# A change to a kernel

A Trainium2 kernel in Tile for eight cores. Each change is traced through the code before it is run; then its result is given, and at the end why.

## The inputs

From the reference program:

~~~python
D_MODEL = 1024
BATCH = 1
SEQ = 512
DEPTH = 1
PLE_DIM = 256
EPS = 1e-6
GLA_HEADS = 4
GLA_DK = D_MODEL // 2 // GLA_HEADS
GLA_DV = D_MODEL // GLA_HEADS
GLA_RANK = 16
GLA_TAU = 16.0
GLA_CHUNK = 64
GLA_QK_W = GLA_HEADS * GLA_DK
GLA_V_W = GLA_HEADS * GLA_DV
ATT_GROUPS = ((128, 1), (512, 4), (2048, 16))
ATT_HEADS_PER_GROUP = 4
ATT_HEAD_DIM = 128
N_ATT_GROUPS = len(ATT_GROUPS)
N_ATT_HEADS = N_ATT_GROUPS * ATT_HEADS_PER_GROUP
ATT_W = ATT_HEADS_PER_GROUP * ATT_HEAD_DIM
ATT_BLOCK = 128
REL_BUCKETS = 32
REL_MAX_DIST = 2048
D_FF = 4 * D_MODEL
NEG_INF = -1e30
SPLIT_SIZES = (GLA_QK_W, GLA_QK_W, GLA_V_W, GLA_V_W, GLA_RANK,
               N_ATT_GROUPS * 3 * ATT_W, 2 * D_MODEL)
IN_COLS = sum(SPLIT_SIZES)
kernel_name = "hybrid_gla_dilated_attn_gated_block"
_drawn_inputs = setup_float32
def setup_float32(seed: int = 0) -> dict:
    key = jax.random.key(0)
    ks = jax.random.split(key, 20)
    def nrm(k, shape, scale):
        return jax.random.normal(k, shape, jnp.float32) * scale
    return {
        "x": nrm(ks[0], (BATCH, SEQ, D_MODEL), 1.0),
        "p": nrm(ks[1], (DEPTH, BATCH, SEQ, PLE_DIM), 1.0),
        "ln1": 1.0 + nrm(ks[2], (DEPTH, D_MODEL), 0.02),
        "w_in": nrm(ks[3], (DEPTH, D_MODEL, IN_COLS), D_MODEL ** -0.5),
        "w_a2": nrm(ks[4], (DEPTH, GLA_RANK, GLA_QK_W), GLA_RANK ** -0.5),
        "b_a": nrm(ks[5], (DEPTH, GLA_QK_W), 0.1),
        "gla_gn": 1.0 + nrm(ks[6], (DEPTH, GLA_V_W), 0.02),
        "w_o_gla": nrm(ks[7], (DEPTH, GLA_V_W, D_MODEL), GLA_V_W ** -0.5),
        "w_o_attn": nrm(ks[8], (DEPTH, ATT_W, D_MODEL), ATT_W ** -0.5),
        "w_out": nrm(ks[9], (DEPTH, D_MODEL, D_MODEL), D_MODEL ** -0.5),
        "ln2": 1.0 + nrm(ks[10], (DEPTH, D_MODEL), 0.02),
        "w_mlp1": nrm(ks[11], (DEPTH, D_MODEL, D_FF), D_MODEL ** -0.5),
        "w_mlp2": nrm(ks[12], (DEPTH, D_FF, D_MODEL), D_FF ** -0.5),
        "ln3": 1.0 + nrm(ks[13], (DEPTH, D_MODEL), 0.02),
        "w_pp": nrm(ks[14], (DEPTH, PLE_DIM, D_MODEL), PLE_DIM ** -0.5),
        "w_pg": nrm(ks[15], (DEPTH, D_MODEL, D_MODEL), D_MODEL ** -0.5),
        "rel_bias": nrm(ks[16], (REL_BUCKETS, N_ATT_HEADS), 0.5),
        "ln_f": 1.0 + nrm(ks[17], (D_MODEL,), 0.02),
    }
def setup_float32(seed=0):
    import zlib
    import numpy as np
    out = dict(_drawn_inputs(seed))
    spreads = {}
    factors = {'ln1': 4.029,
     'b_a': 3.896,
     'gla_gn': 8.0,
     'ln2': 12.282,
     'ln3': 200.0,
     'ln_f': 23.689,
     'rel_bias': 2.988,
     'p': 8.0,
     'w_pp': 8.0,
     'w_pg': 8.0}
    for name, (base, spread) in spreads.items():
        noise = np.random.default_rng([zlib.crc32(name.encode()), seed]).standard_normal(out[name].shape)
        drawn = base * np.exp(spread * noise) if base else spread * noise
        out[name] = __import__('jax').numpy.asarray(drawn.astype(out[name].dtype))
    for name, factor in factors.items():
        out[name] = (out[name] * factor).astype(out[name].dtype)
    return out
def setup_inputs():
    return {k: jnp.asarray(v).astype(jnp.bfloat16) for k, v in setup_float32(0).items()}
~~~

## The kernel

This version passes the check below.

~~~python
from contextlib import ExitStack
import numpy as np
import ml_dtypes
from concourse import mybir, bass
BF = mybir.dt.bfloat16
F32 = mybir.dt.float32
AF = mybir.ActivationFunctionType
ALU = mybir.AluOpType
AX = mybir.AxisListType
EPS = 1e-6
NEG = -1e30
GROUPS = [list(range(8))]
def input_shard_spec():
    c = ("core_a", "core_b", "hbm")
    return {"w_mlp1": (None, None, c), "w_mlp2": (None, c, None)}
def _bucket(n):
    max_exact = 16
    nf = np.maximum(n, 1).astype(np.float32)
    large = max_exact + (np.log(nf / max_exact) / np.log(2048 / max_exact) * 16).astype(np.int32)
    large = np.minimum(large, 31)
    return np.where(n < max_exact, n, large).astype(np.int32)
def _bf(a):
    return np.asarray(a, dtype=np.float32).astype(ml_dtypes.bfloat16)
def _onehot_table():
    oh = np.zeros((33, 3, 384), np.float32)
    m = np.arange(384)
    delta = 255 - m
    for g in range(3):
        if g == 0:
            ok = (delta >= 0) & (delta <= 128)
            dist = np.maximum(delta, 0)
        elif g == 1:
            ok = (delta >= 0) & (delta <= 128)
            dist = np.maximum(delta, 0) * 4
        else:
            ok = (delta >= 0) & (delta <= 127) & (delta % 4 == 0)
            dist = np.maximum(delta, 0) * 4
        b = _bucket(dist)
        for i in range(384):
            if ok[i]:
                oh[b[i], g, i] = 1.0
            else:
                oh[32, g, i] = NEG
    return oh.reshape(33, 3 * 384)
def _perms():
    pm = np.zeros((128, 5, 128), np.float32)
    for r in range(4):
        for mcol in range(128):
            i = mcol % 32
            pm[127 - (4 * i + r), r, mcol] = 1.0
    for mcol in range(128):
        pm[127 - mcol, 4, mcol] = 1.0
    return pm.reshape(128, 640)
def kernel(tc, ins, outs):
    nc = tc.nc
    pid = nc.partition_id()
    h = pid % 4
    c_id = nc.inline_tensor(_bf(np.eye(128, dtype=np.float32)))
    c_pm = nc.inline_tensor(_bf(_perms()))
    c_oh = nc.inline_tensor(_bf(_onehot_table()))
    cm = np.zeros((128, 64), np.float32)
    for a in range(128):
        cm[a, (a % 64):] = 1.0
    c_mask = nc.inline_tensor(_bf(cm))
    SPE = mybir.EngineType.SP
    with tc.sbuf_pool(name="sb", bufs=1) as sb, tc.sbuf_pool(name="wk", bufs=2) as wk, \
            tc.psum_pool(name="ps", bufs=8) as psp, tc.manual_schedule(engines={SPE, mybir.EngineType.Pool, mybir.EngineType.PE}):
        def bank(dt=F32, shape=(128, 512)):
            return psp.tile(list(shape), dt, name="bank", tag="bank")
        class Acc:
            def __init__(self):
                self.first = None
            def mm(self, out, lhsT, rhs, stop=True, **kw):
                i = nc.tensor.matmul(out, lhsT, rhs, start=self.first is None, stop=stop, skip_group_check=True, **kw)
                if self.first is None:
                    self.first = i
                else:
                    tc.add_manual_dep(i.ins, self.first.ins.name,
                                      mybir.DependencyInfo(mybir.DependencyClass.NoSync, mybir.DependencyReason.DATA),
                                      reason="bank start")
                return i
        def after(i, j):
            tc.add_manual_dep(i.ins, j.ins.name,
                              mybir.DependencyInfo(mybir.DependencyClass.NoSync, mybir.DependencyReason.DATA),
                              reason="order")
            return i
        pre_pool = ExitStack()
        pp = pre_pool.enter_context(tc.sbuf_pool(name="pre", bufs=1))
        xt = [pp.tile([128, 1024], BF, name=f"xt{T}") for T in range(4)]
        ident = sb.tile([128, 128], BF, name="ident")
        lnv = sb.tile([32, 128], BF, name="lnv")
        oh = pp.tile([33, 1152], BF, name="oh")
        tab = pp.tile([33, 12], BF, name="tab")
        nc.vector.memset(tab[:], 1.0)
        def load_x(T):
            nc.sync.dma_start(out=xt[T][:], in_=ins["x"][0, 128 * T:128 * T + 128, :])
        def load_ln(i, src):
            nc.sync.dma_start(out=lnv[8 * i:8 * i + 8, :], in_=src.rearrange("(k p) -> k p", p=128))
        load_x(0)
        nc.sync.dma_start(out=ident[:], in_=c_id[:])
        load_ln(0, ins["ln1"][0])
        load_x(1)
        nc.sync.dma_start(out=tab[0:32, :], in_=ins["rel_bias"][:, :])
        nc.sync.dma_start(out=oh[:], in_=c_oh[:])
        load_x(2)
        load_x(3)
        onesb = sb.tile([128, 128], BF, name="onesb")
        nc.vector.memset(onesb[:], 1.0)
        zz = sb.tile([128, 512], BF, name="zz")
        nc.vector.memset(zz[:], 0.0)
        eps = sb.tile([128, 1], F32, name="eps")
        nc.vector.memset(eps[:], EPS)
        ones32 = sb.tile([128, 128], F32, name="ones32")
        nc.vector.memset(ones32[:], 1.0)
        mhalf = sb.tile([128, 4], F32, name="mhalf")
        nc.vector.memset(mhalf[:], -0.5)
        sendO = sb.tile([128, 8, 2, 64], BF, name="sendO")
        sendG = sb.tile([128, 8, 4, 64], BF, name="sendG")
        def warm(n, width=512):
            wb = bank()
            for _ in range(n):
                nc.tensor.matmul(wb[:, 0:width], zz[:, 0:128], zz[:, 0:width], start=True, stop=True)
        tl0 = nc.scalar.preload_act_table_set("natural_log_exp_and_others")
        warm(6)
        ss = sb.tile([128, 4], F32, name="ss")
        rs = sb.tile([128, 4], F32, name="rs")
        hT = pp.tile([128, 8, 512], BF, name="hT")
        identf = sb.tile([128, 128], F32, name="identf")
        lnT = sb.tile([128, 32], F32, name="lnT")
        def square(T, eng):
            junk = pp.tile([128, 1024], BF, name="junk", bufs=2)
            if eng == 0:
                return nc.scalar.activation(out=junk[:], in_=xt[T][:], func=AF.Square, accum_out=ss[:, T:T + 1])
            else:
                return nc.vector.scalar_tensor_tensor(out=junk[:], in0=xt[T][:], scalar=1.0, in1=xt[T][:],
                                               op0=ALU.mult, op1=ALU.mult, accum_out=ss[:, T:T + 1])
        lnp = bank(BF, (128, 32))
        nc.tensor.transpose(lnp[:, 0:8], lnv[0:8, :], ident[0:8, 0:8])
        nc.vector.tensor_copy(out=lnT[:, 0:8], in_=lnp[:, 0:8])
        def half(hb):
            pts = [bank(BF, (128, 4, 256)), bank(BF, (128, 4, 256))]
            for Tl in range(2):
                T = 2 * hb + Tl
                for k in range(8):
                    nc.tensor.transpose(pts[k // 4][:, k % 4, 128 * Tl:128 * Tl + 128], xt[T][:, 128 * k:128 * k + 128], ident[:])
            nc.vector.tensor_tensor(out=hT[:, 0:4, 256 * hb:256 * hb + 256], in0=pts[0][:],
                                    in1=lnT[:, 0:4].unsqueeze(2).broadcast_to([128, 4, 256]), op=ALU.mult)
            for k in range(4):
                ev = nc.scalar.activation(out=hT[:, 4 + k, 256 * hb:256 * hb + 256], in_=pts[1][:, k], func=AF.Copy,
                                          scale=lnT[:, 4 + k:5 + k])
            return ev
        after(square(0, 0), tl0)
        square(1, 1)
        half(0)
        grow = pp.tile([12, 1152], BF, name="grow")
        scr = nc.dram_tensor("scr", [12, 1152], BF)
        sap = scr[:]
        gps = []
        for g in range(3):
            gp = bank(F32, (12, 384))
            nc.tensor.matmul(gp[:], tab[:], oh[:, 384 * g:384 * g + 384], start=True, stop=True)
            gps.append(gp)
        ev = half(1)
        warm(5)
        sqa, sqv = after(square(2, 0), ev), square(3, 1)
        after(nc.scalar.copy(out=grow[:, 0:384], in_=gps[0][:]), sqa)
        after(nc.vector.tensor_copy(out=grow[:, 384:768], in_=gps[1][:]), sqv)
        after(nc.vector.tensor_copy(out=grow[:, 768:1152], in_=gps[2][:]), sqv)
        nc.gpsimd.tensor_copy(out=identf[:], in_=ident[:])
        nc.scalar.activation(out=rs[:], in_=ss[:], func=AF.Ln, scale=1.0 / 1024, bias=eps[:])
        nc.scalar.activation(out=rs[:], in_=rs[:], func=AF.Exp, scale=-0.5)
        rsb = pp.tile([128, 512], F32, name="rsb")
        def spread(vals, name):
            bc = bank(F32, (128, 4, 128))
            for T in range(4):
                dg = wk.tile([128, 128], F32, name=name, tag="dg", bufs=4)
                nc.vector.tensor_scalar(out=dg[:], in0=identf[:], scalar1=vals[:, T:T + 1], scalar2=None, op0=ALU.mult)
                nc.tensor.matmul(bc[:, T], ones32[:], dg[:], start=True, stop=True)
            return bc
        def spread_rs():
            bc = spread(rs, "dgr")
            nc.vector.tensor_copy(out=rsb[:], in_=bc[:].rearrange("p a b -> p (a b)"))
        wi = ins["w_in"][0].rearrange("(k p) n -> p k n", p=128)
        def proj_d(w, c0, width=128):
            ps = bank()
            for k in range(8):
                nc.tensor.matmul(ps[0:width, :], w[:, k, c0:c0 + width], hT[:, k, :], start=k == 0, stop=k == 7)
            return ps
        with tc.If(pid < 4) as cmp:
            with tc.sbuf_pool(name="gla", bufs=1) as ab:
                wa = ab.tile([128, 8, 32], BF, name="wa")
                nc.gpsimd.memset(wa[:], 0.0)
                nc.sync.dma_start(out=wa[:, :, 0:16], in_=wi[:, :, 3072:3088])
                wq = ab.tile([128, 8, 128], BF, name="wq")
                nc.sync.dma_start(out=wq[:], in_=wi[:, :, bass.ds(h * 128, 128)])
                wa2 = ab.tile([128, 128], BF, name="wa2")
                nc.gpsimd.memset(wa2[:], 0.0)
                for j in range(4):
                    nc.sync.dma_start(out=wa2[32 * j:32 * j + 16, :], in_=ins["w_a2"][0][:, bass.ds(h * 128, 128)])
                wk_ = ab.tile([128, 8, 128], BF, name="wkk")
                nc.sync.dma_start(out=wk_[:], in_=wi[:, :, bass.ds(h * 128 + 512, 128)])
                ba = ab.tile([128, 1], BF, name="ba")
                nc.gpsimd.dma_start(out=ba[:], in_=ins["b_a"][0][bass.ds(h * 128, 128)].unsqueeze(1))
                cmask = ab.tile([128, 64], BF, name="cmask")
                nc.sync.dma_start(out=cmask[:], in_=c_mask[:])
                wv = ab.tile([128, 8, 256], BF, name="wv")
                nc.sync.dma_start(out=wv[:], in_=wi[:, :, bass.ds(h * 256 + 1024, 256)])
                wr = ab.tile([128, 8, 256], BF, name="wr")
                nc.sync.dma_start(out=wr[:], in_=wi[:, :, bass.ds(h * 256 + 2048, 256)])
                gn = ab.tile([128, 2], BF, name="gn")
                nc.gpsimd.dma_start(out=gn[:], in_=ins["gla_gn"][0][bass.ds(h * 256, 256)].rearrange("(s p) -> p s", p=128))
                wg = []
                for i in range(2):
                    t = ab.tile([128, 8, 256], BF, name=f"wg{i}")
                    nc.sync.dma_start(out=t[:], in_=wi[:, :, bass.ds(h * 512 + (7696 + 256 * i), 256)])
                    wg.append(t)
                baf = ab.tile([128, 1], F32, name="baf")
                nc.gpsimd.tensor_copy(out=baf[:], in_=ba[:])
                gnh = ab.tile([128, 2], F32, name="gnh")
                nc.gpsimd.tensor_scalar(out=gnh[:], in0=gn[:], scalar1=0.5, scalar2=1.0, op0=ALU.mult, op1=ALU.mult)
                seg = ab.tile([128, 512], F32, name="seg")
                nc.gpsimd.memset(seg[:], 1.0)
                nc.gpsimd.memset(seg[:, ::64], 0.0)
                ATs = ab.tile([128, 4, 128], BF, name="ATs")
                nc.gpsimd.memset(ATs[:], 0.0)
                koP = ab.tile([128, 2, 4, 128], BF, name="koP")
                nc.gpsimd.memset(koP[:], 0.0)
                psa = bank()
                for k in range(8):
                    j = k % 4
                    nc.tensor.matmul(psa[32 * j:32 * j + 32, :], wa[:, k], hT[:, k, :], start=k < 4, stop=k >= 4, tile_position=(0, 32 * j))
                psq = proj_d(wq, 0)
                spread_rs()
                haT = ab.tile([128, 512], BF, name="haT")
                nc.vector.tensor_tensor(out=haT[:], in0=psa[:], in1=rsb[:], op=ALU.mult)
                psk = proj_d(wk_, 0)
                zp = bank()
                nc.tensor.matmul(zp[:], wa2[:], haT[:], start=True, stop=True)
                t1 = ab.tile([128, 512], F32, name="t1")
                nc.scalar.activation(out=t1[:], in_=zp[:], func=AF.Abs, bias=baf[:])
                mn = ab.tile([128, 512], F32, name="mn")
                nc.vector.tensor_scalar(out=mn[:], in0=zp[:], scalar1=baf[:], scalar2=0.0, op0=ALU.add, op1=ALU.min)
                nc.scalar.activation(out=t1[:], in_=t1[:], func=AF.Exp, scale=-1.0)
                nc.scalar.activation(out=t1[:], in_=t1[:], func=AF.Ln, bias=1.0)
                qn = ab.tile([128, 512], F32, name="qn")
                nc.vector.scalar_tensor_tensor(out=qn[:], in0=psq[:], scalar=128 ** -0.5, in1=rsb[:], op0=ALU.mult, op1=ALU.mult)
                nc.vector.tensor_tensor(out=mn[:], in0=mn[:], in1=t1[:], op=ALU.subtract)
                B = ab.tile([128, 512], F32, name="B")
                nc.vector.tensor_tensor_scan(B[:], seg[:], mn[:], 0.0, ALU.mult, ALU.add)
                Bv = B[:].rearrange("p (n c) -> p n c", c=64)
                eb = ab.tile([128, 512], F32, name="eb")
                nc.scalar.activation(out=eb[:], in_=B[:], func=AF.Exp, scale=1.0 / 16)
                enb = ab.tile([128, 512], F32, name="enb")
                nc.scalar.activation(out=enb[:], in_=B[:], func=AF.Exp, scale=-1.0 / 16)
                eo = ab.tile([128, 512], F32, name="eo")
                nc.gpsimd.tensor_tensor(out=eo[:].rearrange("p (n c) -> p n c", c=64),
                                        in0=Bv[:, :, 63:64].broadcast_to([128, 8, 64]), in1=Bv, op=ALU.subtract)
                lexp = nc.scalar.activation(out=eo[:], in_=eo[:], func=AF.Exp, scale=1.0 / 16)
                ebv = eb[:].rearrange("p (n c) -> p n c", c=64)
                kn = ab.tile([128, 512], F32, name="kn")
                nc.vector.tensor_tensor(out=kn[:], in0=psk[:], in1=rsb[:], op=ALU.mult)
                qd = ab.tile([128, 512], BF, name="qd")
                nc.vector.tensor_tensor(out=qd[:], in0=qn[:], in1=eb[:], op=ALU.mult)
                kin = ab.tile([128, 512], BF, name="kin")
                nc.vector.tensor_tensor(out=kin[:], in0=kn[:], in1=enb[:], op=ALU.mult)
                kou = ab.tile([128, 512], BF, name="kou")
                nc.vector.tensor_tensor(out=kou[:], in0=kn[:], in1=eo[:], op=ALU.mult)
                v = ab.tile([128, 4, 256], BF, name="v")
                for T2 in range(2):
                    ps = bank(F32, (128, 2, 256))
                    acc = Acc()
                    for j in range(2):
                        T = 2 * T2 + j
                        for k in range(8):
                            acc.mm(ps[:, j], hT[:, k, 128 * T:128 * T + 128], wv[:, k, :], stop=k == 7)
                    for j in range(2):
                        T = 2 * T2 + j
                        nc.scalar.activation(out=v[:, T], in_=ps[:, j], func=AF.Copy, scale=rs[:, T:T + 1])
                def gate(i):
                    ps = proj_d(wg[i // 2], 128 * (i % 2))
                    gt = ab.tile([128, 512], F32, name="gt", bufs=2)
                    nc.vector.tensor_tensor(out=gt[:], in0=ps[:], in1=rsb[:], op=ALU.mult)
                    nc.scalar.activation(out=sendG[:, :, i, :], in_=gt[:].rearrange("p (r t) -> p r t", t=64), func=AF.Tanh, scale=0.5)
                sg = []
                def rproj(s):
                    ps = proj_d(wr, 128 * s)
                    rr = ab.tile([128, 512], F32, name=f"rr{s}")
                    nc.vector.tensor_tensor(out=rr[:], in0=ps[:], in1=rsb[:], op=ALU.mult)
                    th = ab.tile([128, 512], F32, name=f"th{s}")
                    after(nc.scalar.activation(out=th[:], in_=rr[:], func=AF.Tanh, scale=0.5), lexp)
                    t = ab.tile([128, 512], F32, name=f"sg{s}")
                    nc.vector.scalar_tensor_tensor(out=t[:], in0=th[:], scalar=1.0, in1=rr[:], op0=ALU.add, op1=ALU.mult)
                    sg.append(t)
                rproj(0)
                rproj(1)
                AT = bank(F32, (128, 4, 64))
                accs = [Acc(), Acc()]
                for n in range(8):
                    pr, T = n % 2, n // 2
                    accs[pr].mm(AT[64 * pr:64 * pr + 64, T], kin[:, 64 * n:64 * n + 64], qd[:, 64 * n:64 * n + 64])
                kop = bank(BF, (128, 4, 128))
                for T in range(4):
                    nc.tensor.transpose(kop[:, T], kou[:, 128 * T:128 * T + 128], ident[:])
                for pr in range(2):
                    q0 = 64 * pr
                    nc.vector.tensor_copy(out=koP[q0:q0 + 64, pr], in_=kop[q0:q0 + 64])
                for pr in range(2):
                    q0 = 64 * pr
                    nc.vector.tensor_tensor(out=ATs[q0:q0 + 64, :, q0:q0 + 64], in0=AT[q0:q0 + 64],
                                            in1=cmask[q0:q0 + 64].unsqueeze(1).broadcast_to([64, 4, 64]), op=ALU.mult)
                gate(0)
                Sf = None
                Sb = []
                for n in range(7):
                    pr, T = n % 2, n // 2
                    if n % 2 == 0:
                        up2 = bank(F32, (128, 2, 256))
                        acc = Acc()
                    up = up2[:, n % 2]
                    acc.mm(up, koP[:, pr, T], v[:, T])
                    s_new = ab.tile([128, 256], F32, name=f"S{n}")
                    if n == 0:
                        nc.vector.tensor_copy(out=s_new[:], in_=up)
                    else:
                        nc.vector.scalar_tensor_tensor(out=s_new[:], in0=Sf[:], scalar=ebv[:, n, 63:64], in1=up,
                                                       op0=ALU.mult, op1=ALU.add)
                    Sf = s_new
                    s_b = ab.tile([128, 256], BF, name=f"Sb{n}")
                    nc.gpsimd.tensor_copy(out=s_b[:], in_=s_new[:])
                    Sb.append(s_b)
                gate(1)
                oT = [bank(), bank()]
                accs = [Acc(), Acc()]
                for T in range(4):
                    for s in range(2):
                        accs[s].mm(oT[s][:, 128 * T:128 * T + 128], v[:, T, 128 * s:128 * s + 128], ATs[:, T])
                for n in range(1, 8):
                    for s in range(2):
                        accs[s].mm(oT[s][:, 64 * n:64 * n + 64], Sb[n - 1][:, 128 * s:128 * s + 128],
                                   qd[:, 64 * n:64 * n + 64])
                sq = []
                for s in range(2):
                    t = ab.tile([128, 512], BF, name=f"sq{s}")
                    nc.scalar.activation(out=t[:], in_=oT[s][:], func=AF.Square)
                    sq.append(t)
                o1 = []
                for s in range(2):
                    t = ab.tile([128, 512], F32, name=f"o1{s}")
                    nc.vector.scalar_tensor_tensor(out=t[:], in0=oT[s][:], scalar=gnh[:, s:s + 1], in1=sg[s][:], op0=ALU.mult, op1=ALU.mult)
                    o1.append(t)
                gate(2)
                sqp = bank(F32, (128, 4))
                acc = Acc()
                for T in range(4):
                    for s in range(2):
                        acc.mm(sqp[:, T:T + 1], sq[s][:, 128 * T:128 * T + 128], onesb[:, 0:1], stop=s == 1)
                ro = ab.tile([128, 4], F32, name="ro")
                nc.vector.tensor_scalar(out=ro[:], in0=sqp[:], scalar1=1.0 / 256, scalar2=EPS, op0=ALU.mult, op1=ALU.add)
                nc.gpsimd.tensor_tensor(out=ro[:], in0=ro[:], in1=mhalf[:], op=ALU.pow)
                bc = spread(ro, "dgo")
                for s in range(2):
                    nc.vector.tensor_tensor(out=sendO[:, :, s, :], in0=o1[s][:].rearrange("p (r t) -> p r t", t=64),
                                            in1=bc[:].rearrange("p a b -> p (a b)").rearrange("p (r t) -> p r t", t=64), op=ALU.mult)
                gate(3)
        with cmp.Else():
            with tc.sbuf_pool(name="att", bufs=1) as ab:
                wp = {}
                R = ab.tile([128, 512], BF, name="R")
                pm = ab.tile([128, 640], BF, name="pm")
                wv12 = ab.tile([128, 8, 2, 128], BF, name="wv12")
                order = [(0, 0), (0, 1), (1, 0), (1, 1), (2, 0), (2, 1), (0, 2), (1, 2), (2, 2)]
                for n_, (g, j) in enumerate(order):
                    src = wi[:, :, bass.ds(h * 128 + (3088 + g * 1536 + j * 512), 128)]
                    if j == 2 and g > 0:
                        nc.sync.dma_start(out=wv12[:, :, g - 1, :], in_=src)
                    else:
                        t = ab.tile([128, 8, 128], BF, name=f"w{g}{j}")
                        nc.sync.dma_start(out=t[:], in_=src)
                        wp[g, j] = t
                    if n_ == 3:
                        nc.sync.dma_start(out=scr[:], in_=grow[:])
                    if n_ == 3:
                        nc.sync.dma_start(out=pm[:], in_=c_pm[:])
                        for g in range(3):
                            wd = 256 if g == 0 else 128
                            c0 = 0 if g == 0 else 128 + 128 * g
                            nc.sync.dma_start(out=R[:, c0:c0 + wd],
                                              in_=bass.AP(tensor=sap.tensor, offset=h * 1152 + (g * 4 * 1152 + 384 * g + (128 if g else 0)),
                                                          ap=[[1, 128], [1, wd]]))
                nc.gpsimd.memset(sendO[:], 0.0)
                nc.gpsimd.memset(sendG[:], 0.0)
                negr = ab.tile([1, 128], BF, name="negr")
                nc.vector.memset(negr[:], NEG)
                ind0 = ab.tile([1, 128], BF, name="ind0")
                nc.vector.memset(ind0[:], 0.0)
                nc.vector.memset(ind0[:, 0:32], 1.0)
                qT, kT = {}, {}
                pre = {(0, j): proj_d(wp[0, j], 0) for j in range(2)}
                spread_rs()
                for g in range(3):
                    for j in range(2):
                        ps = pre[g, j] if (g, j) in pre else proj_d(wp[g, j], 0)
                        t = ab.tile([128, 512], BF, name=f"p{g}{j}")
                        if j == 0:
                            nc.vector.scalar_tensor_tensor(out=t[:], in0=ps[:], scalar=128 ** -0.5, in1=rsb[:], op0=ALU.mult, op1=ALU.mult)
                            qT[g] = t
                        else:
                            nc.vector.tensor_tensor(out=t[:], in0=ps[:], in1=rsb[:], op=ALU.mult)
                            kT[g] = t
                rsrp = bank(F32, (128, 4))
                for r in range(4):
                    nc.tensor.matmul(rsrp[:, r:r + 1], rsb[0:1, r::4], ones32[0:1, 0:1], start=True, stop=True)
                rsr = ab.tile([128, 4], F32, name="rsr")
                nc.vector.tensor_copy(out=rsr[:], in_=rsrp[:])
                PT = ab.tile([128, 4, 4, 128], BF, name="PT")
                negm = ab.tile([128, 4], F32, name="negm")
                Z = ab.tile([128, 4], F32, name="Z")
                Ps = []
                def scores(r):
                    S = bank()
                    accs = Acc()
                    accs.mm(S[:, 0:256], pm[:, 128 * r:128 + 128 * r], R[:, 0:256], stop=False)
                    accs.mm(S[:, 256:512], pm[:, 512:640], R[:, 256:512], stop=False)
                    accs.mm(S[:, 0:128], ind0[:], negr[:], stop=False)
                    for g in (1, 2):
                        c0 = 128 + 128 * g
                        accs.mm(S[:, c0:c0 + 128], qT[g][:, r::4], kT[g][:, r::4])
                    for b in range(4):
                        lq = qT[0][:, 128 * b + r:128 * b + 128:4]
                        k0 = max(0, 128 * (b - 1))
                        c0 = 128 if b == 0 else 0
                        accs.mm(S[32 * b:32 * b + 32, c0:256], lq, kT[0][:, k0:128 * b + 128],
                            tile_position=(0, 32 * b))
                    nc.vector.reduce_max(negm[:, r:r + 1], S[:], axis=AX.X, negate=True)
                    P = ab.tile([128, 512], BF, name="P", tag="P", bufs=4)
                    nc.scalar.activation(out=P[:], in_=S[:], func=AF.Exp, bias=negm[:, r:r + 1], accum_out=Z[:, r:r + 1])
                    Ps.append(P)
                def ptrans(r):
                    ptp = bank(BF, (128, 4, 128))
                    for c in range(4):
                        nc.tensor.transpose(ptp[:, c], Ps[r][:, 128 * c:128 * c + 128], ident[:])
                    if r % 2 == 0:
                        nc.vector.tensor_copy(out=PT[:, :, r, :], in_=ptp[:])
                    else:
                        nc.scalar.copy(out=PT[:, :, r, :], in_=ptp[:])
                V0 = ab.tile([128, 4, 128], BF, name="V0")
                V12 = ab.tile([128, 4, 2, 128], BF, name="V12")
                scores(0)
                scores(1)
                v0p = bank(F32, (128, 4, 128))
                acc = Acc()
                for T in range(4):
                    for k in range(8):
                        acc.mm(v0p[:, T], hT[:, k, 128 * T:128 * T + 128], wp[0, 2][:, k], stop=k == 7)
                nc.vector.tensor_tensor(out=V0[:], in0=v0p[:], in1=rs[:].unsqueeze(2).broadcast_to([128, 4, 128]), op=ALU.mult)
                scores(2)
                scores(3)
                ptrans(0)
                ptrans(1)
                rz = ab.tile([128, 4], F32, name="rz")
                for q in range(2):
                    vp = bank(F32, (128, 2, 256))
                    acc = Acc()
                    for j in range(2):
                        for k in range(8):
                            acc.mm(vp[:, j], hT[:, k, 2 * q + j::4], wv12[:, k].rearrange("p a b -> p (a b)"), stop=k == 7)
                    nc.vector.tensor_tensor(out=V12[:, 2 * q:2 * q + 2].rearrange("p j a b -> p j (a b)"), in0=vp[:],
                                            in1=rsr[:, 2 * q:2 * q + 2].unsqueeze(2).broadcast_to([128, 2, 256]), op=ALU.mult)
                    if q == 0:
                        ptrans(2)
                        ptrans(3)
                        nc.vector.reciprocal(rz[:], Z[:])
                rzp = spread(rz, "dgz")
                rzb = ab.tile([128, 4, 128], F32, name="rzb")
                nc.scalar.copy(out=rzb[:], in_=rzp[:])
                O = bank(F32, (128, 4, 128))
                acco = Acc()
                for b in range(4):
                    sl = slice(32 * b, 32 * b + 32)
                    if b > 0:
                        acco.mm(O[:, :, sl], V0[:, b - 1], PT[:, 0, :, sl], stop=False)
                    acco.mm(O[:, :, sl], V0[:, b], PT[:, 1, :, sl], stop=False)
                for r in range(4):
                    acco.mm(O[:, r], V12[:, r, 0], PT[:, 2, r], stop=False)
                    acco.mm(O[:, r], V12[:, r, 1], PT[:, 3, r], stop=True)
                for r in range(4):
                    nc.vector.tensor_tensor(out=sendO[:, :, 0, r::4], in0=O[:, r].rearrange("p (s i) -> p s i", s=8),
                                            in1=rzb[:, r].rearrange("p (s i) -> p s i", s=8), op=ALU.mult)
        def wtile(name, shape):
            return sb.tile(shape, BF, name=name)
        def load(t, src, a0, a1, step=2):
            for a in range(a0, a1, step):
                nc.sync.dma_start(out=t[:, a:a + step], in_=src[:, a:a + step])
        def rows(nm):
            return ins[nm][0].rearrange("(k p) n -> p k n", p=128)
        wog, woa, wout = wtile("wog", [128, 8, 1024]), wtile("woa", [128, 4, 1024]), wtile("wout", [128, 8, 1024])
        w1, w2 = wtile("w1", [128, 8, 512]), wtile("w2", [128, 4, 1024])
        wpg, wpp = wtile("wpg", [128, 8, 1024]), wtile("wpp", [128, 2, 1024])
        xo = sb.tile([64, 1024], BF, name="xo")
        po = sb.tile([64, 256], BF, name="po")
        nc.sync.dma_start(out=xo[:], in_=ins["x"][0][bass.ds(pid * 64, 64), :])
        nc.sync.dma_start(out=po[:], in_=ins["p"][0, 0][bass.ds(pid * 64, 64), :])
        load_ln(1, ins["ln2"][0])
        load_ln(2, ins["ln3"][0])
        load_ln(3, ins["ln_f"])
        load(woa, rows("w_o_attn"), 0, 4)
        load(wog, rows("w_o_gla"), 0, 8)
        load(wout, rows("w_out"), 0, 8)
        pre_pool.close()
        with tc.sbuf_pool(name="late", bufs=1, reuse_waits="tile") as lt:
            lnp2 = bank(BF, (128, 32))
            nc.tensor.transpose(lnp2[:], lnv[:], ident[0:32, 0:32])
            nc.vector.tensor_copy(out=lnT[:, 8:32], in_=lnp2[:, 8:32])
            ln2h = sb.tile([128, 8], F32, name="ln2h")
            nc.gpsimd.tensor_scalar(out=ln2h[:], in0=lnT[:, 8:16], scalar1=0.5, scalar2=1.0, op0=ALU.mult, op1=ALU.mult)
            xop = bank(BF, (128, 8, 64))
            for k in range(8):
                nc.tensor.transpose(xop[:, k], xo[:, 128 * k:128 * k + 128], ident[0:64, 0:64])
            xoT = lt.tile([128, 8, 64], BF, name="xoT")
            nc.vector.tensor_copy(out=xoT[:], in_=xop[:])
            xol = lt.tile([128, 8, 64], F32, name="xol")
            nc.gpsimd.tensor_tensor(out=xol[:], in0=xoT[:], in1=lnT[:, 8:16].unsqueeze(2).broadcast_to([128, 8, 64]), op=ALU.mult)
            pop = bank(BF, (128, 2, 64))
            for k in range(2):
                nc.tensor.transpose(pop[:, k], po[:, 128 * k:128 * k + 128], ident[0:64, 0:64])
            poT = lt.tile([128, 2, 64], BF, name="poT")
            nc.vector.tensor_copy(out=poT[:], in_=pop[:])
            recvG = lt.tile([128, 8, 4, 64], BF, name="recvG")
            recvO = lt.tile([128, 8, 2, 64], BF, name="recvO")
            with tc.collective(replica_groups=GROUPS, shared_outs=[recvG[:], recvO[:]], sems=2) as cc:
                n0 = cc.remote_dma_broadcast_einops(recvO[:], sendO[:], remote_sem=cc.sems[0], rearrange="R p S s t -> S p R s t")
                n1 = cc.remote_dma_broadcast_einops(recvG[:], sendG[:], remote_sem=cc.sems[1], rearrange="R p S s t -> S p R s t")
                warm(10)
                cc.wait_inc(cc.sems[0], n0, acquire=[recvO[:]])
                cc.wait_inc(cc.sems[1], n1, acquire=[recvG[:]])
            nc.vector.tensor_copy(out=w1[0:1, 0, 0:1], in_=recvO[0:1, 0, 0, 0:1])
            load(w1, rows("w_mlp1"), 0, 8, 4)
            load(wpg, rows("w_pg"), 0, 4)
            yg, ya = bank(F32, (128, 8, 64)), bank(F32, (128, 8, 64))
            mixT = lt.tile([128, 8, 64], BF, name="mixT")
            accg, acca = Acc(), Acc()
            rGv = recvG[:].rearrange("p r s t -> p (r s) t")
            for q in range(2):
                for m in range(4 * q, 4 * q + 4):
                    for k in range(4):
                        acca.mm(ya[:, m], woa[:, k, 128 * m:128 * m + 128], recvO[:, 4 + k, 0], stop=k == 3)
                for m in range(4 * q, 4 * q + 4):
                    for k in range(8):
                        accg.mm(yg[:, m], wog[:, k, 128 * m:128 * m + 128], recvO[:, k // 2, k % 2], stop=k == 7)
                sl = slice(4 * q, 4 * q + 4)
                tb = lt.tile([128, 4, 64], F32, name="tb", bufs=2)
                nc.vector.scalar_tensor_tensor(out=tb[:], in0=rGv[:, 8 + 4 * q:12 + 4 * q], scalar=1.0, in1=ya[:, sl], op0=ALU.add, op1=ALU.mult)
                ta = lt.tile([128, 4, 64], F32, name="ta", bufs=2)
                nc.vector.scalar_tensor_tensor(out=ta[:], in0=rGv[:, 4 * q:4 * q + 4], scalar=1.0, in1=yg[:, sl], op0=ALU.add, op1=ALU.mult)
                nc.vector.tensor_tensor(out=mixT[:, sl], in0=ta[:], in1=tb[:], op=ALU.add)
            x1T = lt.tile([128, 8, 64], F32, name="x1T")
            sendX, recvX = [], []
            for q in range(2):
                sendX.append(lt.tile([128, 4, 64], BF, name=f"sendX{q}"))
                recvX.append(lt.tile([128, 8, 4, 64], BF, name=f"recvX{q}"))
            x1p = [bank(F32, (128, 4, 64)), bank(F32, (128, 4, 64))]
            accx = [Acc(), Acc()]
            with tc.collective(replica_groups=GROUPS, shared_outs=[recvX[0][:], recvX[1][:]], sems=2) as cc:
                ni = []
                for kh in range(2):
                    for q in range(2):
                        for m in range(4):
                            mm = 4 * q + m
                            for k in range(4 * kh, 4 * kh + 4):
                                accx[q].mm(x1p[q][:, m], wout[:, k, 128 * mm:128 * mm + 128], mixT[:, k], stop=k == 7)
                        if kh == 1:
                            for m in range(4):
                                mm = 4 * q + m
                                nc.vector.scalar_tensor_tensor(out=sendX[q][:, m], in0=x1p[q][:, m], scalar=ln2h[:, mm:mm + 1],
                                                               in1=xol[:, mm], op0=ALU.mult, op1=ALU.add)
                            ni.append(cc.remote_dma_broadcast_einops(recvX[q][:], sendX[q][:], remote_sem=cc.sems[q], repeat="R p k t -> S p R k t"))
                for q in range(2):
                    sl = slice(4 * q, 4 * q + 4)
                    nc.vector.scalar_tensor_tensor(out=x1T[:, sl], in0=x1p[q][:], scalar=0.5, in1=xoT[:, sl], op0=ALU.mult, op1=ALU.add)
                for q in range(2):
                    cc.wait_inc(cc.sems[q], ni[q], acquire=[recvX[q][:]])
            nc.vector.tensor_copy(out=w2[0:1, 0, 0:1], in_=recvX[1][0:1, 0, 0, 0:1])
            load(w2, rows("w_mlp2"), 0, 4)
            load(wpg, rows("w_pg"), 4, 8)
            load(wpp, rows("w_pp"), 0, 2)
            warm(9)
            def mean_sq(sq, name):
                sp = bank(F32, (128, 64))
                for m in range(8):
                    nc.tensor.matmul(sp[:], onesb[:], sq[:, m], start=m == 0, stop=m == 7)
                return sp
            aT = lt.tile([128, 4, 512], BF, name="aT")
            zb = [bank() for _ in range(4)]
            for q in range(2):
                if q == 1:
                    sq1 = lt.tile([128, 8, 64], BF, name="sq1")
                    nc.scalar.activation(out=sq1[:], in_=x1T[:], func=AF.Square)
                    sp2 = mean_sq(sq1, "sp2")
                    r2 = lt.tile([128, 64], F32, name="r2")
                    nc.vector.tensor_scalar(out=r2[:], in0=sp2[:], scalar1=1.0 / 1024, scalar2=EPS, op0=ALU.mult, op1=ALU.add)
                    nc.vector.reciprocal(r2[:], r2[:])
                    r2l = lt.tile([128, 8, 64], F32, name="r2l")
                    x1l = lt.tile([128, 8, 64], F32, name="x1l")
                    ln3b = lnT[:, 16:24].unsqueeze(2).broadcast_to([128, 8, 64])
                    nc.gpsimd.tensor_tensor(out=r2l[:], in0=r2[:].unsqueeze(1).broadcast_to([128, 8, 64]), in1=ln3b, op=ALU.mult)
                    nc.gpsimd.tensor_tensor(out=x1l[:], in0=x1T[:], in1=ln3b, op=ALU.mult)
                for f in range(4):
                    for k in range(4):
                        nc.tensor.matmul(zb[f][:].rearrange("p (r t) -> p r t", t=64), w1[:, 4 * q + k, 128 * f:128 * f + 128],
                                         recvX[q][:, :, k, :], start=(q == 0 and k == 0), stop=(q == 1 and k == 3))
            for f in range(4):
                rl = lt.tile([128, 512], F32, name="rl", bufs=2)
                nc.scalar.activation(out=rl[:], in_=zb[f][:], func=AF.Relu)
                nc.vector.scalar_tensor_tensor(out=aT[:, f], in0=zb[f][:], scalar=0.0, in1=rl[:], op0=ALU.max, op1=ALU.mult)
            chunks = [(0, 4), (4, 6), (6, 8)]
            sendM = [lt.tile([128, 8, b - a, 64], BF, name=f"sendM{a}") for a, b in chunks]
            recvM = [lt.tile([128, 8, b - a, 64], BF, name=f"recvM{a}") for a, b in chunks]
            with tc.collective(replica_groups=GROUPS, shared_outs=[t[:] for t in recvM], sems=len(chunks)) as cc:
                ni = []
                mp = {}
                for c, (a, b) in enumerate(chunks):
                    if c == 0:
                        for m in range(4):
                            mp[m] = bank()
                        for f in range(4):
                            for m in range(4):
                                nc.tensor.matmul(mp[m][:], w2[:, f, 128 * m:128 * m + 128], aT[:, f], start=f == 0, stop=f == 3)
                    for m in range(a, b):
                        if m >= 4:
                            mp[m] = bank()
                            for f in range(4):
                                nc.tensor.matmul(mp[m][:], w2[:, f, 128 * m:128 * m + 128], aT[:, f], start=f == 0, stop=f == 3)
                        src = mp[m][:].rearrange("p (s t) -> p s t", t=64)
                        if m % 2 == 0:
                            nc.scalar.copy(out=sendM[c][:, :, m - a, :], in_=src)
                        else:
                            nc.vector.tensor_copy(out=sendM[c][:, :, m - a, :], in_=src)
                    ni.append(cc.remote_dma_broadcast_einops(recvM[c][:], sendM[c][:], remote_sem=cc.sems[c], rearrange="R p S m t -> S p R m t"))
                for c in range(len(chunks)):
                    cc.wait_inc(cc.sems[c], ni[c], acquire=[recvM[c][:]])
            ppp = bank(F32, (128, 8, 64))
            acc = Acc()
            for m in range(8):
                for k in range(2):
                    acc.mm(ppp[:, m], wpp[:, k, 128 * m:128 * m + 128], poT[:, k], stop=k == 1)
            pph = lt.tile([128, 8, 64], F32, name="pph")
            tl1 = after(nc.scalar.preload_act_table_set("natural_log_exp_and_others"),
                        nc.scalar.mul(out=pph[:], in_=ppp[:], mul=0.5))
            x2l = lt.tile([128, 8, 64], BF, name="x2l")
            x2 = lt.tile([128, 8, 64], F32, name="x2")
            U = [bank(F32, (128, 4, 64)), bank(F32, (128, 4, 64))]
            accu = [Acc(), Acc()]
            sq2 = lt.tile([128, 8, 64], BF, name="sq2")
            sp3 = bank(F32, (128, 64))
            sms = {}
            def total(c):
                a, b = chunks[c]
                sms[c] = bank(F32, (128, b - a, 64))
                for R_ in range(8):
                    nc.tensor.matmul(sms[c][:], ident[:], recvM[c][:, R_], start=R_ == 0, stop=R_ == 7)
            def residual(c):
                a, b = chunks[c]
                sm = sms[c]
                tl = lt.tile([128, b - a, 64], F32, name=f"tl{c}")
                nc.vector.tensor_tensor(out=tl[:], in0=sm[:], in1=r2l[:, a:b], op=ALU.mult)
                nc.vector.tensor_tensor(out=x2l[:, a:b], in0=tl[:], in1=x1l[:, a:b], op=ALU.add)
                tf = lt.tile([128, b - a, 64], F32, name=f"tf{c}")
                nc.vector.tensor_tensor(out=tf[:], in0=sm[:], in1=r2[:].unsqueeze(1).broadcast_to([128, b - a, 64]), op=ALU.mult)
                nc.vector.tensor_tensor(out=x2[:, a:b], in0=tf[:], in1=x1T[:, a:b], op=ALU.add)
                nc.scalar.activation(out=sq2[:, a:b], in_=x2[:, a:b], func=AF.Square)
            def gate_cols(c):
                a, b = chunks[c]
                for q in range(2):
                    for m in range(4):
                        mm = 4 * q + m
                        for k in range(a, b):
                            accu[q].mm(U[q][:, m], wpg[:, k, 128 * mm:128 * mm + 128], x2l[:, k], stop=k == 7)
            def sums(c):
                a, b = chunks[c]
                for m in range(a, b):
                    nc.tensor.matmul(sp3[:], onesb[:], sq2[:, m], start=m == 0, stop=m == 7)
            total(0)
            residual(0)
            total(1)
            residual(1)
            gate_cols(0)
            total(2)
            residual(2)
            sums(0)
            gate_cols(1)
            sums(1)
            gate_cols(2)
            sums(2)
            r3 = lt.tile([128, 64], F32, name="r3")
            after(nc.scalar.activation(out=r3[:], in_=sp3[:], func=AF.Ln, scale=1.0 / 1024, bias=eps[:]), tl1)
            tl2 = after(nc.scalar.preload_act_table_set("exp_and_others"),
                        nc.scalar.activation(out=r3[:], in_=r3[:], func=AF.Exp, scale=-0.5))
            x3 = lt.tile([128, 8, 64], F32, name="x3")
            x3l = lt.tile([128, 8, 64], BF, name="x3l")
            sq3 = lt.tile([128, 8, 64], BF, name="sq3")
            xk = [bank(BF, (64, 512)), bank(BF, (64, 512))]
            sp4 = bank(F32, (64, 1))
            ths = []
            for q in range(2):
                sl = slice(4 * q, 4 * q + 4)
                ug = lt.tile([128, 4, 64], F32, name="ug", bufs=2)
                nc.vector.tensor_tensor(out=ug[:], in0=U[q][:], in1=r3[:].unsqueeze(1).broadcast_to([128, 4, 64]), op=ALU.mult)
                th = lt.tile([128, 4, 64], F32, name="thf", bufs=2)
                tl3 = after(nc.scalar.activation(out=th[:], in_=ug[:], func=AF.Tanh, scale=0.5), tl2)
                ths.append(th)
            tl4 = after(nc.scalar.preload_act_table_set("natural_log_exp_and_others"), tl3)
            for q in range(2):
                sl = slice(4 * q, 4 * q + 4)
                gp = lt.tile([128, 4, 64], F32, name="gpf", bufs=2)
                nc.vector.scalar_tensor_tensor(out=gp[:], in0=ths[q][:], scalar=1.0, in1=pph[:, sl], op0=ALU.add, op1=ALU.mult)
                nc.vector.tensor_tensor(out=x3[:, sl], in0=gp[:], in1=x2[:, sl], op=ALU.add)
                nc.scalar.activation(out=sq3[:, sl], in_=x3[:, sl], func=AF.Square)
                nc.vector.tensor_tensor(out=x3l[:, sl], in0=x3[:, sl], in1=lnT[:, 24 + 4 * q:28 + 4 * q].unsqueeze(2).broadcast_to([128, 4, 64]), op=ALU.mult)
            for q in range(2):
                for m in range(4):
                    nc.tensor.transpose(xk[q][:, 128 * m:128 * m + 128], x3l[:, 4 * q + m], ident[:])
            for m in range(8):
                nc.tensor.matmul(sp4[:], sq3[:, m], onesb[:, 0:1], start=m == 0, stop=m == 7)
            rf = lt.tile([64, 1], F32, name="rf")
            after(nc.scalar.activation(out=rf[:], in_=sp4[:], func=AF.Ln, scale=1.0 / 1024, bias=eps[0:64]), tl4)
            nc.scalar.activation(out=rf[:], in_=rf[:], func=AF.Exp, scale=-0.5)
            sendF = [lt.tile([64, 512], BF, name=f"sendF{q}") for q in range(2)]
            fin = [lt.tile([64, 8, 512], BF, name=f"fin{q}") for q in range(2)]
            with tc.collective(replica_groups=GROUPS, shared_outs=[fin[0][:], fin[1][:]], sems=2) as cc:
                nc.vector.tensor_scalar(out=sendF[0][:], in0=xk[0][:], scalar1=rf[:], scalar2=None, op0=ALU.mult)
                nc.scalar.activation(out=sendF[1][:], in_=xk[1][:], func=AF.Copy, scale=rf[:])
                ni = []
                for q in range(2):
                    ni.append(cc.remote_dma_broadcast_einops(fin[q][:], sendF[q][:], remote_sem=cc.sems[q], repeat="R p c -> S p R c"))
                for q in range(2):
                    cc.wait_inc(cc.sems[q], ni[q], acquire=[fin[q][:]])
            for hf in range(2):
                nc.sync.dma_start(out=outs[0][0][:, 512 * hf:512 * hf + 512].rearrange("(r q) c -> q r c", q=64),
                                  in_=fin[hf][:])
~~~

## The check

Each version is built for the chip and then run in the instruction-level simulator with its race detector on. The run must end, and the outputs must be finite and agree with the reference within bounds. A version can fail by a data race, a semaphore race, a deadlock, NaN or inf, wrong values, a read of memory that it has not written, or a refusal by the build. The simulator fills memory that was never written with NaN and refuses most reads of bytes that still belong to an earlier tile. Tile gives a tile its slot at its first write; tiles of one tag take their slots in the order in which the code first writes them, while other ready work may be reordered; a deadlock over slots is found when the kernel is built. The race detector takes semaphore waits and drains, with what follows from them, as order. Queue order serves between TensorE's matmuls and transposes, except in the row-tile case below; on another engine it does not order a compute instruction's write after an earlier compute instruction's read, whatever the distance. It also counts as data races, when nothing orders them, two engines on one PSUM bank and 32-partition quadrant, reads included; two matmuls from different row tiles of one tiling mode into one bank and quadrant; and two Pool instructions in which different Q7 cores both read or both write the same 16 partitions, the cores being counted from each operand's start partition. A wait on an engine's compute instruction covers its earlier compute instructions. Most reads of SBUF or PSUM bytes last written under another tensor's name are refused, padding included.

## Change 1, to the kernel above

~~~diff
--- before.py
+++ after.py
@@ -152,23 +152,13 @@
         after(square(0, 0), tl0)
         square(1, 1)
         half(0)
-        grow = pp.tile([12, 1152], BF, name="grow")
-        scr = nc.dram_tensor("scr", [12, 1152], BF)
-        sap = scr[:]
-        gps = []
-        for g in range(3):
-            gp = bank(F32, (12, 384))
-            nc.tensor.matmul(gp[:], tab[:], oh[:, 384 * g:384 * g + 384], start=True, stop=True)
-            gps.append(gp)
+        negr = sb.tile([1, 128], BF, name="negr")
+        nc.vector.memset(negr[:], NEG)
+        ind0 = sb.tile([1, 128], BF, name="ind0")
+        nc.vector.memset(ind0[:], 0.0)
+        nc.vector.memset(ind0[:, 0:32], 1.0)
         ev = half(1)
         warm(5)
-        sqa, sqv = after(square(2, 0), ev), square(3, 1)
-        after(nc.scalar.copy(out=grow[:, 0:384], in_=gps[0][:]), sqa)
-        after(nc.vector.tensor_copy(out=grow[:, 384:768], in_=gps[1][:]), sqv)
-        after(nc.vector.tensor_copy(out=grow[:, 768:1152], in_=gps[2][:]), sqv)
-        nc.gpsimd.tensor_copy(out=identf[:], in_=ident[:])
-        nc.scalar.activation(out=rs[:], in_=ss[:], func=AF.Ln, scale=1.0 / 1024, bias=eps[:])
-        nc.scalar.activation(out=rs[:], in_=rs[:], func=AF.Exp, scale=-0.5)
         rsb = pp.tile([128, 512], F32, name="rsb")
         def spread(vals, name):
             bc = bank(F32, (128, 4, 128))
@@ -177,6 +167,12 @@
                 nc.vector.tensor_scalar(out=dg[:], in0=identf[:], scalar1=vals[:, T:T + 1], scalar2=None, op0=ALU.mult)
                 nc.tensor.matmul(bc[:, T], ones32[:], dg[:], start=True, stop=True)
             return bc
+        def statistics():
+            sqa, sqv = after(square(2, 0), ev), square(3, 1)
+            nc.scalar.activation(out=rs[:], in_=ss[:], func=AF.Ln, scale=1.0 / 1024, bias=eps[:])
+            nc.scalar.activation(out=rs[:], in_=rs[:], func=AF.Exp, scale=-0.5)
+            return sqa, sqv
+        nc.gpsimd.tensor_copy(out=identf[:], in_=ident[:])
         def spread_rs():
             bc = spread(rs, "dgr")
             nc.vector.tensor_copy(out=rsb[:], in_=bc[:].rearrange("p a b -> p (a b)"))
@@ -225,6 +221,7 @@
                 nc.gpsimd.memset(ATs[:], 0.0)
                 koP = ab.tile([128, 2, 4, 128], BF, name="koP")
                 nc.gpsimd.memset(koP[:], 0.0)
+                statistics()
                 psa = bank()
                 for k in range(8):
                     j = k % 4
@@ -364,6 +361,11 @@
                 gate(3)
         with cmp.Else():
             with tc.sbuf_pool(name="att", bufs=1) as ab:
+                hold = ab.tile([1, 8], F32, name="hold")
+                nc.vector.memset(hold[:], 0.0)
+                grow = ab.tile([12, 1152], BF, name="grow")
+                scr = nc.dram_tensor("scr", [12, 1152], BF)
+                sap = scr[:]
                 wp = {}
                 R = ab.tile([128, 512], BF, name="R")
                 pm = ab.tile([128, 640], BF, name="pm")
@@ -389,13 +391,13 @@
                                                           ap=[[1, 128], [1, wd]]))
                 nc.gpsimd.memset(sendO[:], 0.0)
                 nc.gpsimd.memset(sendG[:], 0.0)
-                negr = ab.tile([1, 128], BF, name="negr")
-                nc.vector.memset(negr[:], NEG)
-                ind0 = ab.tile([1, 128], BF, name="ind0")
-                nc.vector.memset(ind0[:], 0.0)
-                nc.vector.memset(ind0[:, 0:32], 1.0)
                 qT, kT = {}, {}
                 pre = {(0, j): proj_d(wp[0, j], 0) for j in range(2)}
+                sqa, sqv = statistics()
+                for g in range(3):
+                    gp = bank(F32, (12, 384))
+                    nc.tensor.matmul(gp[:], tab[:], oh[:, 384 * g:384 * g + 384], start=True, stop=True)
+                    nc.vector.tensor_copy(out=grow[:, 384 * g:384 * g + 384], in_=gp[:])
                 spread_rs()
                 for g in range(3):
                     for j in range(2):
~~~

### Trace

**Step 1. Hunks.**
- Hunk 1 removes the shared `grow` (pool `pp`, [12, 1152] BF), `scr`, `sap`, three `gp` banks and their matmuls. It puts `negr` and `ind0` ([1, 128] BF) in `sb`, with three Vector memsets.
- The same hunk removes the squares of T = 2, 3, the three copies into `grow`, and the Ln and Exp on `rs`. The `identf` copy moves a few lines down.
- Hunk 2 adds `statistics()`, holding squares 2 and 3 with the Ln and Exp on `rs`.
- Hunk 3 calls `statistics()` in the If branch before `psa`.
- Hunk 4 adds, in the Else branch, `hold` ([1, 8] F32, memset), `grow` from `ab`, and `scr` with `sap`.
- Hunk 5 removes the branch's own `negr` and `ind0`. After `pre` it adds `statistics()`, three `gp` matmuls and three Vector copies into `grow`.

**Step 2. `negr` and `ind0`.** Who writes them before the read in `accs.mm(S[:, 0:128], ind0[:], negr[:], stop=False)`? `nc.vector.memset(negr[:], NEG)` covers all 128 elements. `ind0` is zeroed in full, then `nc.vector.memset(ind0[:, 0:32], 1.0)` sets its head. Both live in `sb`, open to the end of the kernel. The values are those of the old code, and the operands are BF in SBUF on partition 0. Each costs 256 bytes per partition, while `pp` loses the 2304 bytes of `grow`, so the growth is small. These are sound.

**Step 3. `rs` and `ss`.** Is each column of `ss` written before the Ln? Columns 0 and 1 come from `square(0, 0)` and `square(1, 1)` outside the If. Columns 2 and 3 come from `square(2, 0)` and `square(3, 1)` inside whichever branch runs. The Ln then reads `ss[:]` in full. In the If branch the call precedes `spread_rs()`, the first reader of `rs`, and the `v` activations that use `rs[:, T:T + 1]` follow. In the Else branch the call precedes `spread_rs()` and the `V0` product. `junk` has two slots, and squares 2 and 3 reuse those of 0 and 1, in a pool that closes only at `pre_pool.close()`. Tile supplies the semaphores for the Vector-to-Scalar handover through `ss`. The statistics close on `statistics()` itself standing in both branches.

**Step 4. `identf` and `ev`.** `spread` reads `identf` in both branches, and `nc.gpsimd.tensor_copy(out=identf[:], in_=ident[:])` is still outside the If and ahead of it. `statistics` closes over `ev`, bound at `ev = half(1)` before either call. The edge is NoSync and both instructions are on Scalar. No order is turned round here.

**Step 5. The new matmuls and PSUM.** Each `gp` is [12, 384] F32, 1536 bytes, within one bank. Contraction runs over 33 partitions: `tab` is [33, 12] and `oh` is [33, 1152]. Row 32 of `tab` is 1.0 from the memset and rows 0 to 31 come from `rel_bias`. For g = 0, 1, 2 the columns are 0:384, 384:768 and 768:1152, covering `grow` completely. The two `pre` banks are live, then three `gp` banks, then `bc` of `spread_rs`. That makes six of eight, and each `gp` is drained by a Vector copy that needs nothing later. PSUM to SBUF on Vector is allowed. The arithmetic is right in itself.

**Step 6. Where is `grow` read?** In the Else branch the order of the code is:
1. `grow = ab.tile([12, 1152], BF, name="grow")`, with no write.
2. The weight loop over nine entries of `order`.
3. The Pool memsets of `sendO` and `sendG`.
4. `pre = {...}`, then `sqa, sqv = statistics()`.
5. The g loop with `nc.vector.tensor_copy(out=grow[:, 384 * g:384 * g + 384], in_=gp[:])`.

Run the weight loop:
- n_ = 0 is (0, 0): load `w00`.
- n_ = 3 is (1, 1): load `w11`, then `if n_ == 3: nc.sync.dma_start(out=scr[:], in_=grow[:])`, then `pm`, then three loads of `R`.
- n_ = 8 is (2, 2): it goes to `wv12[:, :, 1, :]`.

The store of `grow` is thus traced at item 2, and the first write of `grow` at item 5.

**Step 7. Could something make that store wait for the copies?** Tile derives dependencies from accesses already traced. When the store is traced, `grow` has no earlier writer under its name, so there is no read-after-write edge. The later copies get the opposite edge: each writes bytes that the store reads, so it waits for the store. `SPE` is in the `manual_schedule` set, so SP keeps its written order. The diff adds no `add_manual_dep` to the store; `sqa` and `sqv` are returned but unused in this branch. Before the change, the three copies came ahead of the If and filled all 1152 columns, which is the edge now gone.

**Step 8. Does `hold` cover the bytes?** `hold` is 8 F32 on partition 0 under another name, and nothing reads it. Its memset writes no byte under the name `grow`. The store reads 12 partitions of 2304 bytes, none written for this tile.

**Step 9. What follows from the store.** `scr` would take the unwritten bytes, and `R` reads `scr` at offset h * 1152 plus the group term; `R` then feeds `accs.mm(S[:, 0:256], pm[...], R[:, 0:256], ...)`. If the read were let through, NaN would reach the scores, `P`, `sendO` and the outputs of every core. The refused read comes ahead of that. Cores 4 to 7 take this branch on every run.

**Step 10. Another shape of the same fault.** A tile gets its slot at its first write, and here the first write is behind a read. Whether the builder stops at a read with no slot, or finds a cycle between the store and the first copy, the printed lines do not show, and the Trainium skill does not say. The lines do show a read with no writer before it.

**Step 11. Remaining places.** `pm` and the weight tiles keep their loads and readers. The `scr` store and the `R` loads are ordered through Tile's tracking of `scr`, as loads that read what an earlier store writes need a completion wait even on one queue; that order holds, but it carries the wrong content. In the If branch nothing refers to `grow`, `scr` or `gps`.

**Step 12. Weighing.** One fault is certain on every schedule: the SP store of `grow` precedes every write of `grow` in the Else branch. It comes before any bad value can spread. The forecast is a read of memory never written, with a complaint from the build over the slot as the lesser possibility and NaN downstream behind that.

Verdict before the run: it reads memory that it has not written, or goes out of bounds (chance of passing: 2 in 100).

### Result

The version read memory that it had not written, or went out of bounds.

~~~text
concourse.bass_interp.WorkerFailure: Worker process crashed during simulation: 5 (exit code 1), 6 (exit code 1), 7 (exit code 1), 8 (exit code 1)
Worker 5 raised RuntimeError: Attempt to read data for sbuf tensor grow_585 (id: 100) accessed memory that's uninitialized
(The other workers' errors are in this exception's `raised`, and on stderr.)
~~~

## Trying a fix

Step 6 found it: `grow_585` in worker 5's error is the Else branch's `grow`, stored to `scr` at `n_ == 3` before its first write. The repair must trace the store after the three copies, and the `R` loads after the store; `pm` can stay.

~~~diff
--- before.py
+++ after.py
@@ -381,13 +381,5 @@
                         wp[g, j] = t
                     if n_ == 3:
-                        nc.sync.dma_start(out=scr[:], in_=grow[:])
-                    if n_ == 3:
                         nc.sync.dma_start(out=pm[:], in_=c_pm[:])
-                        for g in range(3):
-                            wd = 256 if g == 0 else 128
-                            c0 = 0 if g == 0 else 128 + 128 * g
-                            nc.sync.dma_start(out=R[:, c0:c0 + wd],
-                                              in_=bass.AP(tensor=sap.tensor, offset=h * 1152 + (g * 4 * 1152 + 384 * g + (128 if g else 0)),
-                                                          ap=[[1, 128], [1, wd]]))
                 nc.gpsimd.memset(sendO[:], 0.0)
                 nc.gpsimd.memset(sendG[:], 0.0)
@@ -399,4 +391,11 @@
                     nc.tensor.matmul(gp[:], tab[:], oh[:, 384 * g:384 * g + 384], start=True, stop=True)
                     nc.vector.tensor_copy(out=grow[:, 384 * g:384 * g + 384], in_=gp[:])
+                nc.sync.dma_start(out=scr[:], in_=grow[:])
+                for g in range(3):
+                    wd = 256 if g == 0 else 128
+                    c0 = 0 if g == 0 else 128 + 128 * g
+                    nc.sync.dma_start(out=R[:, c0:c0 + wd],
+                                      in_=bass.AP(tensor=sap.tensor, offset=h * 1152 + (g * 4 * 1152 + 384 * g + (128 if g else 0)),
+                                                  ap=[[1, 128], [1, wd]]))
                 spread_rs()
                 for g in range(3):
~~~

The store now waits for copies that fill all 1152 columns, and the `R` loads follow it ahead of `scores(0)`. SP has issued all nine weight loads by then, so the projections and the `gp` matmuls never wait behind the store, and no cycle arises. Tiles and PSUM banks keep their number. The remaining risk is a fault in the moved statistics or in the branch-local `scr` that the refused read hid. Chance of passing: 88 in 100.

The patched version passed the check.

The run confirms that the Else branch builds and runs with the store and the `R` loads behind the copies, and that no second fault was hidden; it was not run on a chip. The patch cures the fault and keeps the change's move of the work into the branches. It gives up the early place of the store and the `R` loads, which now queue behind the last five weight loads. No other place needs mending.

## Why change 1 failed

The deciding rule is that Tile builds its dependencies from the accesses in traced order, so a read waits only for writes traced before it. The refusal of the unwritten read is from the message. Before the change, the three copies into `grow` stood ahead of the If and filled all 1152 columns.

A chip would be harmed (not run): leftover SBUF bytes would go through `scr` and `R` into the scores in place of the bias and mask table.

The trace in hindsight. The forecast was right. Steps 6 and 7 hold and decided it. The recounts hold too: 1152 BF elements are 2304 bytes, and the two `pre` banks, three `gp` banks and `bc` that step 5 names make six. Step 10 left open whether the builder would stop first; the result settles that the program was built and the simulator refused the read. Step 9's NaN in the outputs was never reached. Step 11's order between the `scr` store and the `R` loads rests on the builder's tracking of a hand-built access pattern; the patched version keeps the pair in that order and passed.

To carry over. When the producer of a tile is moved down into a branch, find every read of that tile, DMA stores buried in load loops included, and check that each is still traced after the writes.
